# A change to a kernel

A Trainium2 kernel in Tile. Each change is traced through the code before it is run; then its result is given, and at the end why.

## The inputs

From the reference program:

~~~python
D_MODEL = 1024
BATCH = 1
SEQ = 512
DEPTH = 1
N_HEADS = 8
HEAD_DIM = 64
D_ATT = N_HEADS * HEAD_DIM
IDX_HEADS = 8
IDX_DIM = 32
TOPK_MAX = 256
Q_BLOCK = 128
D_RNN = 1024
RNN_BLOCKS = 16
RNN_BW = D_RNN // RNN_BLOCKS
CONV_W = 4
LRU_C = 8.0
D_FF = 2816
EPS = 1e-6
SPLITS = (D_ATT, HEAD_DIM, HEAD_DIM, IDX_HEADS * IDX_DIM, IDX_DIM, IDX_HEADS,
          D_RNN, D_RNN, D_MODEL, D_MODEL)
N_IN = sum(SPLITS)
kernel_name = "hybrid_dsa_rglru_macaron"
_drawn_inputs = setup_inputs
def setup_inputs(seed: int = 0) -> dict:
    key = jax.random.key(seed)
    ks = jax.random.split(key, 24)
    f32 = jnp.float32
    def w(k, shape, fan_in):
        return jax.random.normal(k, shape, f32) * (fan_in ** -0.5)
    def gain(k, shape):
        return 1.0 + 0.01 * jax.random.normal(k, shape, f32)
    u = jax.random.uniform(ks[13], (DEPTH, D_RNN), f32, minval=0.9, maxval=0.999)
    a0 = u ** (1.0 / LRU_C)
    lam = jnp.log(a0) - jnp.log1p(-a0)
    return {
        "x": jax.random.normal(ks[0], (BATCH, SEQ, D_MODEL), f32),
        "ffn1_norm": gain(ks[1], (DEPTH, D_MODEL)),
        "ffn1_wg": w(ks[2], (DEPTH, D_MODEL, D_FF), D_MODEL),
        "ffn1_wu": w(ks[3], (DEPTH, D_MODEL, D_FF), D_MODEL),
        "ffn1_wd": w(ks[4], (DEPTH, D_FF, D_MODEL), D_FF),
        "mix_norm": gain(ks[5], (DEPTH, D_MODEL)),
        "w_in": w(ks[6], (DEPTH, D_MODEL, N_IN), D_MODEL),
        "conv_w": w(ks[7], (DEPTH, CONV_W, D_RNN), CONV_W),
        "conv_b": 0.01 * jax.random.normal(ks[8], (DEPTH, D_RNN), f32),
        "rg_wa": w(ks[9], (DEPTH, RNN_BLOCKS, RNN_BW, RNN_BW), RNN_BW),
        "rg_ba": 0.01 * jax.random.normal(ks[10], (DEPTH, D_RNN), f32),
        "rg_wx": w(ks[11], (DEPTH, RNN_BLOCKS, RNN_BW, RNN_BW), RNN_BW),
        "rg_bx": 0.01 * jax.random.normal(ks[12], (DEPTH, D_RNN), f32),
        "rg_lam": lam,
        "w_att_proj": w(ks[14], (DEPTH, D_ATT, D_MODEL), D_ATT),
        "w_rnn_proj": w(ks[15], (DEPTH, D_RNN, D_MODEL), D_RNN),
        "w_out": w(ks[16], (DEPTH, D_MODEL, D_MODEL), D_MODEL),
        "ffn2_norm": gain(ks[17], (DEPTH, D_MODEL)),
        "ffn2_wg": w(ks[18], (DEPTH, D_MODEL, D_FF), D_MODEL),
        "ffn2_wu": w(ks[19], (DEPTH, D_MODEL, D_FF), D_MODEL),
        "ffn2_wd": w(ks[20], (DEPTH, D_FF, D_MODEL), D_FF),
        "final_norm": gain(ks[21], (D_MODEL,)),
    }
def setup_inputs(seed=0):
    import zlib
    import numpy as np
    out = dict(_drawn_inputs(seed))
    spreads = {}
    factors = {'ffn1_norm': 8.0,
     'mix_norm': 7.183,
     'conv_b': 12.101,
     'rg_ba': 64.0,
     'rg_bx': 64.0,
     'ffn2_norm': 55.463,
     'final_norm': 30.109}
    for name, (base, spread) in spreads.items():
        noise = np.random.default_rng([zlib.crc32(name.encode()), seed]).standard_normal(out[name].shape)
        drawn = base * np.exp(spread * noise) if base else spread * noise
        out[name] = __import__('jax').numpy.asarray(drawn.astype(out[name].dtype))
    for name, factor in factors.items():
        out[name] = (out[name] * factor).astype(out[name].dtype)
    return out
~~~

## The kernel

This version passes the check below. Parts that the changes do not touch are left out, as marked.

~~~python
from contextlib import ExitStack
import numpy as np
import concourse.bass as bass
import concourse.tile as tile
from concourse import mybir
from concourse._compat import with_exitstack
from concourse.masks import make_identity
F32 = mybir.dt.float32
F32R = mybir.dt.float32r
AF = mybir.ActivationFunctionType
ALU = mybir.AluOpType
P = 128
S = 512
D = 1024
KD = D // P
DFF = 2816
KF = DFF // P
# ... lines 18 to 20 left out
QB = 128
NQ = S // QB
# ... lines 23 to 54 left out
V_G1, V_GM, V_G2, V_GF = 0, 8, 16, 24
# ... lines 56 to 64 left out
        self.ready, self.read, self.writer, self.table = {}, {}, {}, None
# ... lines 66 to 76 left out
    def add(self, which, cost, outs, ins):
        start = self.time[which]
        for i in ins:
            start = max(start, self.seen(i, which))
        for o in outs:
            start = max(start, self.ready.get(self.key(o), -1.0), self.read.get(self.key(o), -1.0))
        end = self.time[which] = start + cost
        for i in ins:
            self.read[self.key(i)] = max(end, self.read.get(self.key(i), 0.0))
        for o in outs:
            self.ready[self.key(o)], self.writer[self.key(o)] = end, which
# ... lines 88 to 96 left out
        self.ready[self.key(out)] = self.read[self.key(src)] = self.time["DMA"] + lag
# ... lines 98 to 110 left out
class Stage:
# ... lines 112 to 114 left out
    def add(self, name, engine, dur, needs, fn, lag=0.0, at=0.0):
        needs = [(n, 0.0) if type(n) is str else n for n in needs]
        self.ops[name] = dict(engine=engine, dur=dur, needs=needs, fn=fn, lag=lag, at=at)
    def run(self, free, chain):
# ... lines 119 to 132 left out
        while left:
# ... lines 134 to 149 left out
            for at, name in sorted(starts):
                e = ops[name]["engine"]
                late, since, held = best[e]
# ... lines 153 to 194 left out
    def dma_start(self, out, src, **kw):
        self.plan.copy(out, src, self.which)
        return self.engine.dma_start(out, src, **kw)
# ... lines 198 to 209 left out
def hybrid_kernel(ctx, tc, xt, xrow, vec, w1s, w1u, w1d, wm, wki, wrg, watt, wrnn, wout, w2u, w2d, gf, out):
    nc = tc.nc
    plan = Plan()
    V, A = plan.engine("DVE", nc.vector), plan.engine("ACT", nc.scalar)
    G, T = plan.engine("POOL", nc.gpsimd), plan.engine("PE", nc.tensor)
    Q = plan.engine("SP", nc.sync)
    const = ctx.enter_context(tc.tile_pool(name="const", bufs=1))
# ... lines 217 to 223 left out
    wsp = ctx.enter_context(tc.tile_pool(name="wsp", bufs=3))
    tmp = ctx.enter_context(tc.tile_pool(name="tmp", bufs=4))
    patt = ctx.enter_context(tc.tile_pool(name="patt", bufs=3))
    small = ctx.enter_context(tc.tile_pool(name="small", bufs=4))
# ... lines 228 to 231 left out
    WMAX = KD * P
    mixing, loans = [], []
    def nm(s):
        cnt[0] += 1
        return f"{s}_{cnt[0]}"
    def slot(dt=F32, name="s", last=False):
        if loans and last:
            return loans.pop()
        if mixing:
            plan.free("slot", SLOTS - 2 * COUPLES)
            held = plan.live["slot"]
            spare = [h for h in mixing if plan.key(h) not in held]
            if spare and dt is F32:
                return plan.take("slot", spare[-last])
        return plan.take("whole", plan.take("slot", big.tile([P, S], dt, tag="slot", name=nm(name))))
    def couple(dt=F32, name="c"):
        return plan.take("couple", couples.tile([P, WMAX], dt, tag="couple", name=nm(name)))
    def work(name="t", cols=S):
        return plan.take("tmp", tmp.tile([P, cols], F32, tag="tmp", name=nm(name)))
    def awork(name="a"):
        return patt.tile([P, S], F32, tag="att", name=nm(name))
    def psum(tag="mm"):
        return psp.tile([P, S], F32, tag=tag, name=nm(tag))
    def psaux():
        return psum("aux")
# ... lines 257 to 260 left out
    mean = const.tile([P, P], F32, name="mean")
    epst = const.tile([P, 1], F32, name="epst")
    acc = resid.tile([P, S], F32, name="acc")
    rstd = resid.tile([P, S], F32, name="rstd")
    def col(base, k):
        return vt[:, base + k:base + k + 1]
    def wtiles(cols):
        r = raw.tile([P, WMAX], F32, tag="raw", name=nm("wr"))[:, :cols]
        h = wsp.tile([P, WMAX], F32R, tag="wh", name=nm("wh"))[:, :cols]
        l = wsp.tile([P, WMAX], F32R, tag="wl", name=nm("wl"))[:, :cols]
# ... lines 271 to 274 left out
    def wload(src, cols):
        r, h, l = wtiles(cols)
        Q.dma_start(r, src)
        wsplit(r, h, l)
        return h, l
    def mm3(ps, w, c, y, start, stop):
        h, l = w
        yh, yl = y
        T.matmul(ps, h[:, c], yh, start=start, stop=False)
        T.matmul(ps, h[:, c], yl, start=False, stop=False)
        T.matmul(ps, l[:, c], yh, start=False, stop=stop)
    def gemm(ps, w, ys, ks, first=True, last=True, m=P, since=0, upto=None):
        n = len(ks)
        for i, k in list(enumerate(ks))[since:upto]:
# ... lines 289 to 292 left out
    def square(k, sq, E):
        if E is A:
# ... lines 295 to 304 left out
            plan.drop(sq)
    def norm_tile(k, g, sums=True):
        if sums:
            norm_sum(k)
        yh, yl = slot(F32R, "yh"), slot(F32R, "yl")
        A.activation(yh, x[k], AF.Copy, scale=col(g, k))
        V.scalar_tensor_tensor(yl, x[k], col(g, k), f(yh), op0=ALU.mult, op1=ALU.subtract)
# ... lines 312 to 339 stand in the diff
        yield waits("ACT", pb)
        A.activation(rstd[:, blocks[0] * QB:(blocks[-1] + 1) * QB], pb, AF.Copy)
    def norm_rest(steps):
        for _ in steps:
            pass
    lo, hi = slice(0, HS), slice(HS, S)
    def operand_steps(add, g, soon, free_when):
        moving.update((n, [None] * (KD // 2)) for n in ("n11", "b21", "t2", "t1", "r", "q", "n22"))
        held, pa, pb, pairs, taken = [], {}, {}, {}, []
        def place(name):
            if free_when() and not taken:
                taken.append(True)
                for k in ("pth", "ptl"):
                    t = ptp.tile([P, NQ * S], F32R, tag=k, name=nm("cm"))
                    held.extend(t[:, i * S:(i + 1) * S] for i in range(NQ))
            return held.pop(0) if held and (g != V_G2 or name in ("n11", "b21")) else slot(F32R, "cm")
# ... lines 356 to 364 left out
        def rounding(name, j, src, sign, both):
            def go():
                o = moving[name][j] = place(name)
                A.activation(o[:, lo], src(), AF.Copy, scale=sign)
                if both:
                    A.activation(o[:, hi], src(), AF.Copy, scale=-sign)
            return go
        def operand(name, j, src, needs, sign=1.0):
# ... lines 373 to 382 left out
            else:
                add(key, "POOL", 0.9, [key + "h"], lambda: G.dma_start(moving[name][j][:, hi], src(), accum_op=ALU.add), lag=5.5)
# ... lines 385 to 401 left out
    class Halves:
        def __init__(self, *tiles):
            self.tiles = tiles
        def __getitem__(self, key):
            rows_, c = key
            i, start = divmod(c.start or 0, S)
            return self.tiles[i][rows_, start:(c.stop or WMAX) - i * S]
    class Group:
        pass
    def group(wu, n, j, soon=False, first=True):
# ... lines 412 to 439 left out
        def sums(n=(0, 1)):
# ... lines 441 to 455 left out
    def ffn_up(y, wu, n0, hs, plain, g, waiting=(), given=(), ahead=None, begin=None, early=None, more=None):
# ... lines 457 to 461 left out
        raws, split_, sums, gates = list(given), [], [], []
# ... lines 463 to 469 left out
            h, l = (wsp.tile([P, WMAX], F32R, tag=t, name=nm(t)) for t in ("wh", "wl"))
# ... lines 471 to 488 left out
        units, spare = {}, halves_[KF - plain:]
# ... lines 490 to 501 left out
        at = {step: i for i, step in enumerate(stream)}
        def pair_tile(*ids):
            t = [wsp.tile([P, WMAX], F32R, tag=t, name=nm(t)) for t in ("wh", "wl")]
# ... lines 505 to 671 left out
        def all_products(times, at_, before, waiting, free_when):
# ... lines 673 to 678 left out
                split_.append(tuple(wsp.tile([P, WMAX], F32R, tag=t, name=nm(t)) for t in ("wh", "wl")))
# ... lines 680 to 686 left out
                add(f"wl{d}", "DVE", 1.14, [f"wh{d}"], lambda d=d: V.tensor_sub(split_[d][1], raws[d], f(split_[d][0])))
            for n, (pg, pu_) in enumerate(waiting):
# ... lines 689 to 705 left out
            for d, (n, j) in enumerate(direct):
# ... lines 707 to 712 left out
                if d or not times.get("begun"):
                    pe(f"D{d}.0", 2.72, [f"wl{d}"] + [f"{k}{m}" for k in "gu" for m in range(2) if waiting and n % 2], half(0))
# ... lines 715 to 748 left out
                add(f"wl.{i}", "DVE", 0.61, [f"wh.{i}"], lambda i=i, part=part: V.tensor_sub(part()[1], source(i), f(part()[0])))
# ... lines 750 to 779 left out
                add(f"l{o_}", "DVE", 0.62, [f"r{o_}"], lambda i=i, w=w: V.tensor_sub(units[i][1], ws[w].s2, f(units[i][0])))
# ... lines 781 to 835 left out
            for i in range(len(stream)):
                for n, parts_ in enumerate(ahead(i - len(stream))):
# ... lines 838 to 841 left out
                    for k, (engine, dur, fn, _) in enumerate(parts_):
                        name = f"T{i}.{n}.{k}"
# ... lines 844 to 850 left out
        def first_tiles():
# ... lines 852 to 854 left out
            norm = norm_steps(acc)
            h, l = (wsp.tile([P, WMAX], F32R, tag=t, name=nm(t)) for t in ("wh", "wl"))
# ... lines 857 to 870 left out
            all_products(dict(before=6.8, free=dict(PE=0.0, ACT=0.6, DVE=0.6, POOL=6.4)), dict(x=2.9, s=11.4), 1, waiting,
                         lambda: len(split_) > 3)
        def second_tiles():
            given_, (splits, groups) = early
            raws.extend(given_)
            ws.extend(groups)
            split_.extend(splits)
            norm = norm_steps(acc)
            sums.append(psum("aux"))
            gemm(sums[0], split_[0], y, range(KD), last=False, upto=KD // 2)
            for _ in range(3):
                next(norm)
            gemm(sums[0], split_[0], y, range(KD), first=False, last=False, since=KD // 2, upto=KD - 2)
            norm_rest(norm)
            gemm(sums[0], split_[0], y, range(KD), first=False, since=KD - 2)
            all_products(dict(begun=0.7, free=dict(PE=0.0, ACT=0.0, DVE=-0.5, POOL=0.0)), dict(x=-1.5, s=-1.5), 0, (),
# ... lines 887 to 896 left out
    def block_down(wd, plain, pairs, sums, made=None):
# ... lines 898 to 901 left out
            steps += run_(3, 6) + run_(7) + [(7, x_), (3, x_)] + run_(3, 6, None)
        else:
            steps += run_(3) + [(3, x_), (7, x_)] + run_(7)
        steps += [(4, x_), None] + run_(4)
        index = {s: i for i, s in enumerate(steps)}
        tasks = {}
        def task(i, *fs):
# ... lines 909 to 915 stand in the diff
                if type(i) is not int:
                    Q.dma_start(raws[key][:, :i.shape[-1]], i)
                    return
                late = not made and key in ((4, 0), (4, 1))
                (G if late else Q).dma_start(raws[key], wd[i])
            return [("SP", 0.6, load, False)]
        def unit(i, *srcs, n=None):
            n = n or WMAX // len(srcs)
            cols = n * len(srcs)
            def high():
                units[i // 2] = [wsp.tile([P, WMAX], F32R, tag=t, name=nm(t)) for t in ("wh", "wl")]
                for k, src in enumerate(srcs):
                    A.activation(units[i // 2][0][:, k * n:(k + 1) * n], src(), AF.Copy)
            def low():
                h, l = units[i // 2]
                for k, src in enumerate(srcs):
                    c = slice(k * n, (k + 1) * n)
                    V.tensor_sub(l[:, c], src(), f(h[:, c]))
            return [("ACT", 0.05 + 0.93 * cols / WMAX, high, True), ("DVE", 0.06 + 1.09 * cols / WMAX, low, True)]
# ... lines 935 to 937 left out
        def difference(n):
            ra[n] = two(slot(F32, "cr"))
            V.tensor_sub(ra[n], a(n, hi), b(n, hi))
        def reduced(n):
            if made:
                V.tensor_sub(a(n, hi), a(n, hi), a(n, lo))
            else:
                t = two(slot(F32, "cr"))
                A.activation(t, a(n, lo), AF.Copy, scale=-1.0)
                G.dma_start(a(n, hi), t, accum_op=ALU.add)
        SRC = {1: lambda n: a(n, lo), 5: lambda n: a(n, hi), 6: lambda n: a(n, lo), 3: lambda n: b(n, hi),
               7: lambda n: ra[n], 4: lambda n: a(n, lo), 2: lambda n: b(n, lo)}
        def operand(p, n):
            sign, made_ = -1.0 if p in (1, 3) else 1.0, []
            def high():
                made_.extend((slot(F32R, "ch"), slot(F32R, "cl")))
                for k in range(2):
                    c = (lo, hi)[k]
                    turned[p, 2 * n + k] = tuple(t[:, c] for t in made_)
                A.activation(two(made_[0]), SRC[p](n), AF.Copy, scale=sign)
# ... lines 958 to 967 left out
        def joined_base(n, k, row):
            if n == len(joined):
                joined.append(couple(F32, "sj"))
            Q.dma_start(joined[n][:, k * S:(k + 1) * S], rest(row))
        def joined_add(n, k, src):
            G.dma_start(joined[n][:, k * S:(k + 1) * S], src(), accum_op=ALU.add)
        if made:
            for at, n, k, row in ((-5, 0, 0, 2), (-4, 0, 1, 0), (-3, 1, 0, 2), (-2, 1, 1, 1)):
                task(at, [("SP", 0.6, lambda n=n, k=k, row=row: joined_base(n, k, row), False)])
            for at, n, k, src in ((1, 0, 0, lambda: rest(3)), (2, 1, 0, lambda: rest(0)), (10, 0, 1, lambda: joined[0][:, :S]),
                                  (20, 1, 1, lambda: joined[0][:, S:])):
                task(at, lambda n=n, k=k, src=src: joined_add(n, k, src))
        else:
            parts_ = {}
            def joined_load(row):
                parts_[row] = slot(F32, "sj")
                Q.dma_start(parts_[row], rest(row))
# ... lines 985 to 988 left out
            for at, row in ((-9, 0), (-8, 1), (3, 2), (5, 3)):
                task(at, [("SP", 0.6, lambda row=row: joined_load(row), False)])
            for at, o, m, n in ((20, "w5", 2, 3), (21, 2, 2, 0), (22, 0, 0, "w5"), (23, 1, 1, 0)):
                task(at, lambda o=o, m=m, n=n: joined_sum(o, m, n))
        used = []
        for i in range(0, len(steps), 2):
            st = steps[i]
            p, j = st
            if j == pairs:
                if not made:
                    srcs = [lambda k=k: parts_[k] for k in {1: (0, 1), 5: ("w5", 0), 3: (1, 2), 4: (3,)}[p]]
                    task(i - 4, unit(i, *srcs, n=S))
                    continue
                if p in (5, 7):
                    task(i - 4, unit(i, lambda n=(5, 7).index(p): joined[n]))
# ... lines 1004 to 1006 left out
                task(i - 4, unit(i, lambda key=key, c=src.shape[-1]: raws[key][:, :c], n=src.shape[-1]))
# ... lines 1008 to 1010 left out
            if p in (1, 4, 2):
                key = (p, n)
                used.append([i - 4, key, {1: 0, 2: 1, 4: 3}[p] * (pairs // 2) + n])
                srcs = [lambda key=key: raws[key]]
            elif made:
                key = (p, n)
                used.append([i - 4, key, made[p][n]])
                srcs = [lambda key=key: raws[key]]
            elif p == 7:
                srcs = [lambda n=n, k=k: s3[n][k] for k in range(2)]
            else:
                srcs = [lambda n=n: sums[n]]
            if p == 1:
                task(j, lambda n=n: difference(n))
            if p == 2:
                task(i, lambda n=n: reduced(n))
            if p == 5 and not made:
                def base(n=n):
                    sums.append(couple(F32, "sm"))
                    Q.dma_start(sums[n], blocks(2, n))
                def add(n=n):
                    G.dma_start(sums[n], blocks(3, n), accum_op=ALU.add)
                at = SUMS_AT[n]
                task(at, [("SP", 0.6, base, False)])
                task(at + 3, [("POOL", 1.2, add, False)])
            if p == 7 and not made:
# ... lines 1037 to 1047 stand in the diff
                task(index[5, j] - 3, second)
            if p == 3 and not made:
                def fourth(n=n):
                    G.dma_start(sums[n], blocks(1, n), accum_op=ALU.add)
                task(index[6, j] - 3, fourth)
            before = {1: 6, 6: 6, 7: i - index[5, j] - 1, 4: i - (index[7, j] if made else index[3, j] + 6)}.get(p, 5)
            if p == 6:
                task(i - before - 1, lambda n=n: V.tensor_sub(a(n, lo), b(n, hi), a(n, hi)))
            if p == 4:
                task(i - before - 1, lambda n=n: V.tensor_sub(a(n, lo), b(n, lo), a(n, lo)))
            task(i - before, operand(p, n))
            task(i - 4, unit(i, *srcs))
        used.sort(key=lambda u: u[0])
        for n, (first, key, i) in enumerate(used):
# ... lines 1062 to 1065 left out
            task(at, fetch(key, i))
        def parts_of(t):
            return t if type(t) is list else [("DVE", 0.4, t, False)]
        def tasks_at(i):
            for t in tasks.pop(i, ()):
                for _, _, fn, _ in parts_of(t):
                    fn()
        def take(i):
            return [parts_of(t) for t in tasks.pop(i, ())]
        d.take, d.task = take, task
        d.ends = [{st[0]: i for i, st in way if st} for way in (list(enumerate(steps))[::-1], enumerate(steps))]
        d.steps, d.index, d.tasks, d.tasks_at, d.units, d.turned = steps, index, tasks, tasks_at, units, turned
        return d
    def joined_operands(d, hs):
# ... lines 1080 to 1082 left out
            return [("DVE", 0.35, lambda: V.tensor_sub(o(), m(), n()), False)]
        def operand(p, src, sign=1.0):
            def high():
                t = slot(F32R, "cx")
                d.turned[p, joined_] = t[:, lo], t[:, hi]
                A.activation(t[:, lo], src(), AF.Copy, scale=sign)
                if sign > 0:
                    A.activation(t[:, hi], src(), AF.Copy, scale=-1.0)
            def low():
                h, l = d.turned[p, joined_]
                if sign > 0:
                    G.dma_start(l, src(), accum_op=ALU.add)
# ... lines 1095 to 1100 left out
        for n, parts_ in enumerate(turns_):
            d.task(JOINED_AT + n * JOINED_EVERY, parts_)
    ADDS = {1: [(0, 0, -1)], 5: [(1, 1, 1)], 6: [(1, 0, -1)], 3: [(1, 0, -1)], 7: [(1, 1, 1)], 2: [(0, 0, 1)], 4: [(0, 1, 1)]}
    CHAIN = {6: 1, 7: 1, 4: 1, 3: 5}
    V.memset(mean, 1.0 / D)
    V.memset(epst, EPS)
    make_identity(nc, ident)
    idle_ps, ones = psaux(), nc.const_aps.tensor(1.0, [P, P], F32)
# ... lines 1109 to 1112 left out
    firsts = [(raw.tile([P, WMAX], F32, tag="raw", name=nm("wr")), *(wsp.tile([P, WMAX], F32R, tag=t, name=nm(t)) for t in ("wh", "wl")))
              for _ in range(KD // 2 - 1)]
    firsts.append([couple(dt, "wf") for dt in (F32, F32R, F32R)])
    AH = [ptp.tile([P, NQ * S], F32, tag=k, name=nm("ahead")) for k in ("pth", "ptl")]
# ... lines 1117 to 1130 left out
        warm = small.tile([P, 1], F32, tag="st", name="warm")
# ... lines 1132 to 1161 left out
    sums = []
    d1 = block_down(w1d, PLAIN1, PAIRS1, sums)
# ... lines 1164 to 1167 left out
    def decay():
        zt = slot(F32, "zt")
        z, e, s_, s2 = (zt[:, 8 * i:8 * i + 8] for i in range(4))
        lam = vt[:, V_LAM:V_LAM + 8]
        A.activation(z, lam, AF.Abs)
        A.activation(e, z, AF.Exp, scale=-1.0)
        yield
        V.tensor_scalar(z, e, 2.0, None, op0=ALU.add)
        V.reciprocal(z, z)
        V.tensor_mul(s_, e, z)
        V.tensor_mul(s2, s_, s_)
# ... lines 1179 to 1183 left out
        V.scalar_tensor_tensor(cc, cc, 1.0, s_, op0=ALU.add, op1=ALU.mult)
        V.tensor_scalar(z, lam, -1.0, 0.0, op0=ALU.mult, op1=ALU.max)
        V.scalar_tensor_tensor(cc, cc, 2.0, z, op0=ALU.mult, op1=ALU.add)
        V.tensor_scalar(cc, cc, -8.0, None, op0=ALU.mult)
        V.tensor_scalar(hb, hb, 0.5, None, op0=ALU.mult)
# ... lines 1189 to 1195 left out
    for n, job in enumerate(jobs):
# ... lines 1197 to 1204 left out
    def mixer_fetch():
        if len(mixer_raws) < len(loads_):
            job = loads_[len(mixer_raws)]
            n, m = KD, columns(job)[1]
            r = raw.tile([P, WMAX], F32, tag="raw", name=nm("wr"))
            Q.dma_start(r[:, :n * m], kinds[job[0]](int(job[1:])))
            mixer_raws.append(r)
    def mixer_begin():
# ... lines 1213 to 1219 stand in the diff
                v = lambda t, w: t[:, :n * w].rearrange("p (k c) -> p k c", c=w)
                rv, hv = v(r, m), v(h, P)
                A.activation(hv[:, :, 0:m], rv, AF.Copy)
                A.activation(hv[:, :, m:64], rv[:, :, 0:64 - m], AF.Copy)
            mixer_begun.append((r, h, l))
    def mixer_prepare():
        if len(mixer_ws) < len(mixer_begun):
            n, m = KD, columns(loads_[len(mixer_ws)])[1]
            r, h, l = mixer_begun[len(mixer_ws)]
            if m == P:
                V.tensor_sub(l, r, f(h))
            else:
                v = lambda t, w: t[:, :n * w].rearrange("p (k c) -> p k c", c=w)
                rv, hv = v(r, m), v(h, P)
                V.tensor_sub(hv[:, :, 64:64 + m], rv, f(hv[:, :, 0:m]))
            mixer_ws.append((h, l))
    y, banks1 = [], {}
    steps, index, last = d1.steps, d1.index, len(d1.steps) - TAIL
    firsts1, lasts1 = d1.ends
    xr1, ssr, turned1 = [], const.tile([P, 2 * NQ], F32, name="ssr"), {}
# ... lines 1240 to 1243 left out
    def load_rows(s_, half):
        if not xr1:
            for t in ("pth", "ptl"):
                xr1.append(ptp.tile([P, NQ * S], F32, tag=t, name=nm("xr")).rearrange("p (m c) -> p m c", m=2))
        c = slice(half * S, (half + 1) * S)
        Q.dma_start(xr1[s_][:, :, c], xrow[s_ * HS:(s_ + 1) * HS, c].rearrange("(m p) c -> p m c", m=2))
    def chain1(p, m):
        key = CHAIN.get(p, p), m
        if key not in banks1:
            banks1[key] = psum("aux" if p == 2 else "mm")
        return banks1[key]
    def products1(i, ms=range(2)):
        if steps[i] is None:
            return
        h, l = (t[:, i % 2 * S:(i % 2 + 1) * S] for t in d1.units[i // 2])
        p, j = steps[i]
        sh, sl = d1.turned[p, j]
        starts = p in (1, 2, 5) and i == firsts1[p]
        opens = dict(skip_group_check=p not in (1, 2, 5))
        for m in ms:
            o, th, tl = chain1(p, m), sh[:, m * QB:(m + 1) * QB], sl[:, m * QB:(m + 1) * QB]
            T.matmul(o, th, h, start=starts, stop=False, **opens)
            T.matmul(o, tl, h, start=False, stop=False, **opens)
            T.matmul(o, th, l, start=False, stop=i == lasts1[p], **opens)
    def result1(p, m, s_, half, sign):
        r = rows1(2 * s_ + m, half)
        V.scalar_tensor_tensor(r, chain1(p, m), 0.5 * sign, r, op0=ALU.mult, op1=ALU.add)
    def results1(i):
        st = steps[i]
        if st and i == lasts1[st[0]]:
            for a in ADDS[st[0]]:
                for m in range(2):
                    result1(st[0], m, *a)
    def square_row(m, half):
        A.activation(work("sq"), rows1(m, half), AF.Square, accum_out=ssr[:, half * NQ + m:half * NQ + m + 1])
    def spread_row(m, half):
        u, turned1[m, half] = work("xp"), awork("xq")
        A.copy(bits(u).rearrange("p (k h t) -> p k h t", k=NQ, h=2), bits(rows1(m, half)).rearrange("p (k t h) -> p k h t", k=NQ, h=2))
        nc.sync.dma_start_transpose(bits(turned1[m, half]).rearrange("p (g r) -> p g r", r=QB), bits(u))
    def merge_row(m, half):
        src = bits(turned1.pop((m, half))).rearrange("p (k h r) -> p k r h", k=NQ, h=2)
        for i in range(2):
            to = bits(xs[2 * half + i]).rearrange("p (k r h) -> p k r h", k=2, h=2)
            A.copy(to[:, :, m * QB:(m + 1) * QB, :], src[:, 2 * i:2 * i + 2])
    def upper_half(k):
        y.append((slot(F32R, "yh"), slot(F32R, "yl")))
        A.activation(y[k][0][:, hi], x[k][:, hi], AF.Copy, scale=col(V_GM, k))
# ... lines 1291 to 1310 stand in the diff
        cs = decay()
        turn_ = lasts1[7]
        for i in range(last):
            if i in (turn_ - 1, turn_ + 1):
                for m in range(2):
                    for k in (0, 1) if i < turn_ else (0, 2):
                        products1(i + k, (m,))
            elif i not in (turn_, turn_ + 3):
# ... lines 1319 to 1324 left out
            if i > index[6, 0]:
                next(cs, None)
            for f_, args in late1.pop(i, ()):
                f_(*args)
        results1(last - 1)
        assert not late1
        for m in range(2):
# ... lines 1332 to 1340 stand in the diff
            ends.extend(aux() for _ in range(2))
        for k in range(NQ):
            T.transpose(ends[k // 2][:, (k % 2 * 2 + m) * QB:(k % 2 * 2 + m + 1) * QB], rows1(m, 1)[:, k * QB:(k + 1) * QB], ident)
        if not m:
            return
        for k in range(NQ):
            src, (h, l) = ends[k // 2][:, k % 2 * HS:(k % 2 + 1) * HS], y[NQ + k]
            A.activation(h[:, lo], src, AF.Copy, scale=col(V_GM, NQ + k))
            V.scalar_tensor_tensor(l[:, lo], src, col(V_GM, NQ + k), f(h[:, lo]), op0=ALU.mult, op1=ALU.subtract)
        for t, pt in zip(xs[2:], ends):
            A.activation(t.rearrange("p (k r) -> p k r", k=2)[:, :, :HS], pt.rearrange("p (k r) -> p k r", k=2), AF.Copy)
        plan.drop(*ends)
# ... lines 1353 to 1358 stand in the diff
        r, w = slot(F32, "gr")[:, :2 * P], slot(F32R, "gw")
        h, l = w[:, :2 * P], w[:, 2 * P:]
        G.dma_start(r, wrg[t])
        yield waits("ACT", r)
        A.activation(h, r, AF.Copy)
        yield waits("DVE", h)
        V.tensor_sub(l, r, f(h))
# ... lines 1366 to 1372 left out
    AM, ready = {}, set()
    def aux():
        return plan.take("aux", psaux())
# ... lines 1376 to 1379 left out
    def due(item, slack=None):
        if item[0] is None:
            return True
        which, tiles, na, nt, ns, key, nm, nw, late, nr = item[0]
        now = plan.time["PE"]
# ... lines 1385 to 1387 left out
        if key and key not in ready:
# ... lines 1389 to 1391 left out
        if nw > plan.free("tmp", 4) or nm > plan.free("mm", 4) or na > plan.free("aux", 4) or nt > plan.free("att", 3) or ns > plan.free("slot", SLOTS - 2 * COUPLES):
            return False
        if slack is not None and which != "PE" and plan.time[which] > now + slack * (1 + (which == "ACT") * AS):
            return False
        margin = EARLY if which != "PE" else -late
# ... lines 1397 to 1405 left out
    def masks():
        first = slot(F32, "am")
        G.memset(first[:, :QB], 0.0)
        G.affine_select(out=first[:, :QB], in_=first[:, :QB], pattern=[[-1, QB]], base=0,
                        channel_multiplier=1, compare_op=ALU.is_ge, fill=-NEG)
        yield waits("PE", KI, key="KI")
        steps = [(qb, h) for qb in range(1, NQ) for h in range(8)]
        ams, pls, rls = {}, {}, {}
        for n in range(len(steps) + 4):
            if n >= 4:
                qb, h = steps[n - 4]
                nk = (qb + 1) * QB
                rl = rls.pop((qb, h))
# ... lines 1419 to 1443 left out
            if n < len(steps):
                qb, h = steps[n]
                nk = (qb + 1) * QB
                yield waits("PE", QI[h], aux=1, key=h + 1)
# ... lines 1448 to 1452 left out
    def top_keys():
        for _ in range(1, NQ):
# ... lines 1455 to 1459 left out
            for r in range(TOPK // 8):
                m8 = small.tile([P, 8], F32, tag="m8", name=nm("m8"))
# ... lines 1462 to 1467 left out
    def head(qb, half, j, out, before):
# ... lines 1469 to 1475 left out
        yield waits("PE", QS[h], KL, aux=1)
# ... lines 1477 to 1481 left out
        st = small.tile([P, 4], F32, tag="st", name=nm("st"))
# ... lines 1483 to 1495 left out
        yield waits("ACT", st)
        A.activation(pm[:, :nk], pm[:, :nk], AF.Copy, scale=st[:, 2:3])
        yield waits("PE", pm, aux=1)
# ... lines 1499 to 1517 left out
        yield waits("PE", ptl, aux=1)
# ... lines 1519 to 1560 left out
    def second_weights():
        for pair in AT:
            plan.drop(*pair)
        t = [ptp.tile([P, NQ * S], F32, tag=k, name=nm("ahead")) for k in ("pth", "ptl")]
        raws = [q[:, i * WMAX:(i + 1) * WMAX] for q in t for i in range(2)]
        for i, r in enumerate(raws):
            Q.dma_start(r, w2u[i // 2, i % 2])
# ... lines 1568 to 1575 left out
        for i in (2, 3):
            h, l = couple(F32R, "wh"), couple(F32R, "wl")
            wsplit(raws[i], h, l)
# ... lines 1579 to 1586 left out
        early.extend((raws, (splits, [o for o, *_ in groups])))
        for r in raws[:2]:
            h, l = (wsp.tile([P, WMAX], F32R, tag=t, name=nm(t)) for t in ("wh", "wl"))
# ... lines 1590 to 1594 left out
    made = {p: [scratch.tile([P, WMAX + 16], F32, name=f"w{p}{n}")[:, :WMAX] for n in range(PAIRS2 // 2)] for p in (5, 7, 6, 3)}
    def sums_ahead():
# ... lines 1597 to 1600 left out
        for i in range(len(todo_) + 3):
# ... lines 1602 to 1605 left out
            if i >= 3:
                p, n = todo_[i - 3]
                nc.gpsimd.dma_start(made[p][n], second[p](n), accum_op=ALU.add)
# ... lines 1609 to 1611 left out
    def run_jobs():
# ... lines 1613 to 1615 left out
        for i, job in enumerate(jobs):
            ys, then = uses[job[0]](int(job[1:]))
            n, m = columns(job)
            load, at_ = place_[i]
# ... lines 1620 to 1623 left out
            for k in range(n):
                if i == 0 and k in (0, 2):
                    turn_rows(k // 2)
                if m == P:
                    mm3(ps, ws[load], slice(at_ + k * P, at_ + (k + 1) * P), ys[k], k == 0, k == n - 1)
                else:
                    if k:
                        T.matmul(ps[:m, :], ws[load][0][:, k * P:k * P + m], ys[k][1], start=False, stop=False)
# ... lines 1632 to 1638 stand in the diff
                    mixer_fetch()
                if k in (1, 5) and i > order[f"x{KD - 1}"] + 1 and not turning:
                    next(adding, None)
                if k == 5 and i >= len(jobs) - KD:
                    next(sooner, None)
                if k == n - 1:
                    if load != place_.get(i + 1, (None,))[0]:
# ... lines 1646 to 1652 left out
    wi = const.tile([P, NQ * 8], F32, name="wi")
# ... lines 1654 to 1659 left out
    def index_key(ps):
# ... lines 1661 to 1673 left out
        ready.add("KI")
    def index_query(t):
        def then(ps):
# ... lines 1677 to 1686 left out
            for j in range(4):
                q = QI[4 * t + j]
                for g, src in enumerate((qh, ql, qh, ql)):
                    yield waits("PE", src)
                    Q.dma_start(f(q[32 * g:32 * g + 32, :]), f(src[32 * j:32 * j + 32, :]))
                    yield waits("SP")
                ready.add(4 * t + j + 1)
# ... lines 1694 to 1700 stand in the diff
            if k < KD:
                yield waits("DVE", rstd, tmps=1)
                t = work("yf")
                V.scalar_tensor_tensor(t, x[k], col(V_GM, k), rstd, op0=ALU.mult, op1=ALU.mult)
                if k < COUPLES:
                    yield waits("ACT", t)
                    hl = couple(F32R, "yn")
# ... lines 1708 to 1713 left out
            if k:
                t, h, l = held.pop(0)
# ... lines 1716 to 1719 left out
    def key_value(ps):
        yield waits("DVE", ps, rstd, key="KI", tmps=1)
        kv, kw = work("kv"), joint.pop()
# ... lines 1723 to 1725 left out
        yield waits("PE", kw, aux=1, slots=3, rounded=3)
# ... lines 1727 to 1730 left out
        for b in range(NQ):
            T.transpose(pv[:, b * QB:(b + 1) * QB], kw[:, b * QB:(b + 1) * QB], ident)
# ... lines 1733 to 1737 left out
        blocks = pv.rearrange("p (b c) -> p b c", c=QB)
        pvv = blocks[:, :, 64:128]
# ... lines 1740 to 1743 left out
        V.tensor_scalar(wi.rearrange("p (b c) -> p b c", c=8), blocks[:, :, 32:40], 8 ** -0.5, 32 ** -0.5,
                        op0=ALU.mult, op1=ALU.mult)
        ready.add("wi")
# ... lines 1747 to 1749 left out
    def query(t):
        def then(ps):
# ... lines 1752 to 1754 left out
            for j in range(2):
                A.activation(QS[2 * t + j][o[j], :], ps[o[j], :], AF.Copy, scale=-1.0)
# ... lines 1757 to 1761 left out
            if t == 3:
# ... lines 1763 to 1765 left out
                ready.add("QS")
        return then
    def recurrent(t):
        def then(ps):
# ... lines 1770 to 1793 left out
            yield waits("PE", *xs, rgw[t][1], mm=2)
# ... lines 1795 to 1848 left out
        A.activation(small.tile([P, NQ], F32, tag="st", name=nm("warm"))[:, :1], epst, AF.Sigmoid)
# ... lines 1850 to 1899 left out
        V.scalar_tensor_tensor(m, m, 1.0, ps, op0=ALU.add, op1=ALU.mult)
# ... lines 1901 to 1908 left out
        V.scalar_tensor_tensor(sg, sg, 1.0, ps, op0=ALU.add, op1=ALU.mult)
# ... lines 1910 to 1925 left out
    def output(t):
        def then(ps):
# ... lines 1928 to 1931 left out
            if t < KEPT:
# ... lines 1933 to 1935 left out
                yield waits("PE", to)
# ... lines 1937 to 1952 left out
        for at in ATT:
# ... lines 1954 to 1989 left out
    steps, index, units, turned, tasks_at = d2.steps, d2.index, d2.units, d2.turned, d2.tasks_at
# ... lines 1991 to 2011 left out
        key = CHAIN.get(p, p), m
        if key not in banks:
# ... lines 2014 to 2028 left out
    def rows(m, half):
# ... lines 2030 to 2041 left out
        for half in range(2):
# ... lines 2043 to 2045 left out
    def squares(m, half, ss, E=A):
# ... lines 2047 to 2059 left out
    def norm_root(m):
        ss = norms[m]
        A.activation(ss[:, 3:4], ss[:, 2:3], AF.Sqrt, scale=1.0 / D, bias=ss[:, 1:2])
        rs = norms[m] = st_("rs", "m8")
# ... lines 2064 to 2067 left out
    def scaled(m, E=Q):
        rs, o = norms[m][:, 0:1], [slot(F32, "o") for _ in range(2)]
        A.activation(o[0], rows(m, 0), AF.Copy, scale=rs)
        E.dma_start(out[m * QB:(m + 1) * QB, :S], o[0])
        V.scalar_tensor_tensor(o[1], rows(m, 1), rs, gb[1], op0=ALU.mult, op1=ALU.mult)
        Q.dma_start(out[m * QB:(m + 1) * QB, S:], o[1])
    late, first7, last3 = {}, index[7, 0], lasts_[3]
    then = lambda i, f_, *a: late.setdefault(i, []).append((f_, a))
    for (m, half), at_ in MERGES.items():
# ... lines 2077 to 2087 left out
    with tc.manual_schedule(engines=ENGINES):
# ... lines 2089 to 2109 left out
        V.scalar_tensor_tensor(r, chain(4, 0), 0.5, r, op0=ALU.mult, op1=ALU.add)
# ... lines 2111 to 2114 left out
        V.scalar_tensor_tensor(r, chain(4, 1), 0.5, r, op0=ALU.mult, op1=ALU.add)
# ... lines 2116 to 2119 left out
        rs = norms[0][:, 0:1]
        A.activation(o0, rows(0, 0), AF.Copy, scale=rs)
# ... lines 2122 to 2124 left out
        V.tensor_scalar(o1, o1, rs, None, op0=ALU.mult)
        Q.dma_start(out[:QB, S:], o1)
        norm_root(1)
        o0, o1, rs, c = slot(F32, "o"), slot(F32, "o"), norms[1][:, 0:1], out[QB:2 * QB]
        A.activation(o0, rows(1, 0), AF.Copy, scale=rs)
# ... lines 2130 to 2138 left out
def _layout(i):
    def blocks(d, plain):
        pairs = KF - plain >> 1
        t = d[0].reshape(KF, P, 2, S)
        both = t[plain:].reshape(pairs // 2, 2, 2, P, 2, S).transpose(4, 2, 0, 3, 1, 5).reshape(2 * pairs, P, 2 * S)
        rest = t[:plain].reshape(plain // 2, 2, P, 2, S).transpose(3, 0, 2, 1, 4).reshape(plain, P, 2 * S)
        return np.concatenate([both, rest])
# ... lines 2146 to 2184 left out
~~~

## The check

Each version is built for the chip and then run in the instruction-level simulator with its race detector on. The run must end, and the outputs must be finite and agree with the reference within bounds. A version can fail by a data race, a semaphore race, a deadlock, NaN or inf, wrong values, a read of memory that it has not written, or a refusal by the build. The simulator fills memory that was never written with NaN and refuses most reads of bytes that still belong to an earlier tile. Tile gives a tile its slot at its first write; tiles of one tag take their slots in the order in which the code first writes them, while other ready work may be reordered; a deadlock over slots is found when the kernel is built.

## Change 1, to the kernel above

~~~diff
--- before.py
+++ after.py
@@ -312,28 +312,24 @@
         return yh, yl
     def waits(which, *tiles, aux=0, att=0, slots=0, key=None, mm=0, tmps=0, late=LATE, rounded=0):
         return which, tiles, aux, att, slots, key, mm, tmps, late, rounded
-    def norm_steps(*sums, blocks=range(NQ), total=None):
-        n = len(blocks)
+    def norm_steps(*sums, blocks=range(NQ)):
+        pc, n = psaux(), len(blocks)
+        for i, a in enumerate(sums):
+            if i:
+                yield waits("PE", a)
+            for j, b in enumerate(blocks):
+                T.matmul(pc[:, j * QB:(j + 1) * QB], a[:, b * QB:(b + 1) * QB], mean, start=i + j == 0,
+                         stop=i == len(sums) - 1 and j == n - 1)
+        yield waits("ACT", pc)
         sd = small.tile([P, NQ], F32, tag="st", name=nm("sd"))[:, :n]
-        if total is not None:
-            yield waits("DVE", total)
-            V.tensor_add(sd, total[:, :n], total[:, n:])
-            yield waits("ACT", sd)
-            A.activation(sd, sd, AF.Sqrt, scale=1.0 / D, bias=epst)
-        else:
-            pc = psaux()
-            for i, a in enumerate(sums):
-                if i:
-                    yield waits("PE", a)
-                for j, b in enumerate(blocks):
-                    T.matmul(pc[:, j * QB:(j + 1) * QB], a[:, b * QB:(b + 1) * QB], mean, start=i + j == 0,
-                             stop=i == len(sums) - 1 and j == n - 1)
-            yield waits("ACT", pc)
-            A.activation(sd, pc.rearrange("p (b c) -> p b c", c=QB)[:, :n, 0], AF.Sqrt, bias=epst)
+        A.activation(sd, pc.rearrange("p (b c) -> p b c", c=QB)[:, :n, 0], AF.Sqrt, bias=epst)
         yield waits("DVE", sd)
         rs = small.tile([P, NQ], F32, tag="m8", name=nm("rs"))[:, :n]
         V.reciprocal(rs, sd)
         yield waits("PE", rs, late=0.1)
+        yield from spread_root(rs, blocks)
+    def spread_root(rs, blocks):
+        n = len(blocks)
         pb = psaux()[:, :n * QB]
         for j in range(n):
             T.transpose(pb[:, j * QB:(j + 1) * QB], rs[:, j:j + 1].to_broadcast([P, P]), ident)
@@ -909,7 +905,7 @@
             tasks.setdefault(i, []).extend(fs)
         def blocks(b, n):
             return wd[b * (pairs // 2) + n]
-        units, turned, ra, raws, s3 = {}, {}, {}, {}, {}
+        units, turned, ra, raws, s3, seconds = {}, {}, {}, {}, {}, {}
         def fetch(key, i):
             def load():
                 raws[key] = raw.tile([P, WMAX], F32, tag="raw", name=nm("wr"))
@@ -1037,11 +1033,17 @@
                 def base(n=n, k=0):
                     s3.setdefault(n, []).append(slot(F32, "s3"))
                     Q.dma_start(s3[n][k], blocks(2, n)[:, k * S:(k + 1) * S])
+                def other(n=n, k=0):
+                    seconds[n, k] = slot(F32, "s1")
+                    Q.dma_start(seconds[n, k], blocks(0, n)[:, k * S:(k + 1) * S])
                 def add(n=n, k=0):
-                    G.dma_start(s3[n][k], blocks(0, n)[:, k * S:(k + 1) * S], accum_op=ALU.add)
-                for k in range(2):
-                    task(i + k - 14, lambda base=base, k=k: base(k=k))
-                    task(i + k - 12, lambda add=add, k=k: add(k=k))
+                    V.tensor_add(s3[n][k], s3[n][k], seconds.pop((n, k)))
+                task(i - 14, base)
+                task(i - 13, other)
+                task(i - 6, add)
+                task(i - 12, lambda base=base: base(k=1))
+                task(i - 11, lambda other=other: other(k=1))
+                task(i - 5, lambda add=add: add(k=1))
             if p == 6 and not made:
                 def second(n=n):
                     G.dma_start(sums[n], blocks(0, n), accum_op=ALU.add)
@@ -1213,7 +1215,7 @@
         if len(mixer_begun) < len(loads_):
             n, m = KD, columns(loads_[len(mixer_begun)])[1]
             r = mixer_raws[len(mixer_begun)]
-            h, l = (wsp.tile([P, WMAX], F32R, tag=t, name=nm(t)) for t in ("wh", "wl"))
+            h, l = (wsp.tile([P, WMAX], F32R, tag=t, name=nm(t)) for t in ("wh", "wl")) if m == P else (couple(F32R, "wk"), None)
             if m == P:
                 A.activation(h, r, AF.Copy)
             else:
@@ -1291,20 +1293,21 @@
         V.scalar_tensor_tensor(y[k][1][:, hi], x[k][:, hi], col(V_GM, k), f(y[k][0][:, hi]), op0=ALU.mult, op1=ALU.subtract)
     late1 = {}
     then1 = lambda i, f_, *a: late1.setdefault(i, []).append((f_, a))
-    for i, (s_, half) in zip((1, 2, 8, 14), ((0, 0), (1, 1), (1, 0), (0, 1))):
+    for i, (s_, half) in zip((3, lasts1[1], lasts1[2], firsts1[7]), ((0, 0), (1, 1), (1, 0), (0, 1))):
         then1(i, load_rows, s_, half)
-    for p, s_, half, at in ((2, 0, 0, (2, 4, 8)), (3, 1, 0, (2, 4, 8)), (7, 1, 1, (1, 3, 7))):
+    for p, s_, half, at in ((2, 0, 0, (2, 4, 11)), (3, 1, 0, (2, 4, 10)), (7, 1, 1, (1, 3, 8))):
         for m in range(2):
             then1(lasts1[p] + at[0] + m, spread_row, 2 * s_ + m, half)
             then1(lasts1[p] + at[1] + m, square_row, 2 * s_ + m, half)
             then1(lasts1[p] + at[2] + m, merge_row, 2 * s_ + m, half)
     for k in range(KD // 2):
-        then1(lasts1[3] + 10 + k, lambda k=k: y.append(norm_tile(k, V_GM, False)))
-        then1(lasts1[7] + 8 + k // 2, upper_half, k + KD // 2)
+        then1(lasts1[7] + 2 + k, lambda k=k: y.append(norm_tile(k, V_GM, False)))
     for n in range(RAWS):
         then1(index[4, 3 + 2 * n] - 4, mixer_fetch)
-    then1(index[4, 4], mixer_begin)
-    then1(index[4, 4], mixer_prepare)
+    for j in (4, 6):
+        then1(index[4, j], mixer_begin)
+        then1(index[4, j], mixer_prepare)
+    then1(index[4, 6], lambda: A.activation(small.tile([P, 4], F32, tag="st", name=nm("root"))[:, :1], epst, AF.Sqrt))
     with tc.manual_schedule(engines=ENGINES):
         assert min(d1.tasks) >= 0
         plan.clear()
@@ -1332,9 +1335,15 @@
             for i in range(last, len(steps)):
                 products1(i, (m,))
             result1(4, m, *ADDS[4][0])
-            square_row(m, 1)
-        mixer_begin()
-        mixer_prepare()
+            if not m:
+                square_row(0, 1)
+                for k in range(KD // 2, KD):
+                    upper_half(k)
+        square_row(1, 1)
+        sd, rs1 = (small.tile([P, NQ], F32, tag=t, name=nm("rs")) for t in ("st", "m8"))
+        V.tensor_add(sd, ssr[:, :NQ], ssr[:, NQ:])
+        A.activation(sd, sd, AF.Sqrt, scale=1.0 / D, bias=epst)
+        V.reciprocal(rs1, sd)
     ends = []
     def turn_rows(m):
         if not ends:
@@ -1353,6 +1362,7 @@
         for t in ("pth", "ptl"):
             q = ptp.tile([P, NQ * S], F32R, tag=t, name=nm("QI"))
             QI.extend(q[:, j * S:(j + 1) * S] for j in range(4))
+        ready.add("rows")
     rgw, turning = {}, []
     def gate_weights(t):
         yield waits("PE", slots=2, rounded=1)
@@ -1632,7 +1642,7 @@
                     T.matmul(ps[:64 + m, :], ws[load][0][:, k * P:k * P + 64 + m], ys[k][0], start=k == 0, stop=k == n - 1)
                     if not k:
                         T.matmul(ps[:m, :], ws[load][0][:, k * P:k * P + m], ys[k][1], start=False, stop=False)
-                if k == 1 and not at_:
+                if k == 1 + (not i) and not at_:
                     mixer_begin()
                 if k == 3 and not at_:
                     mixer_prepare()
@@ -1694,7 +1704,8 @@
             plan.drop(qh, ql)
         return then
     def normalize():
-        yield from norm_steps(total=ssr)
+        yield waits("PE", rs1, key="rows", late=0.1)
+        yield from spread_root(rs1, range(NQ))
         ready.add("norm")
         held = []
         for k in range(KD + 1):
~~~

### Trace

**Step 1. Inventory.**
- `norm_steps`: the `total` branch goes and the tail becomes `spread_root`. Touches PSUM `aux` and `small` tags `st`, `m8`.
- `block_down`: new dict `seconds`.
- p == 7: each `s3` sum becomes two SP loads and a DVE add instead of an accumulating POOL DMA. One more `slot` tile per half.
- `mixer_begin`: a narrow job uses `couple(F32R, "wk")` and `None`, not a `wh`/`wl` pair.
- Tail: `upper_half` for k = 4..7 after m = 0; `sd`, `rs1` computed there.
- `turn_rows`: `ready.add("rows")`. `run_jobs`: first `mixer_begin` at k = 2. `normalize`: waits for `rs1` and key `rows`.

**Step 2. norm_steps.** Do callers counting yields still line up? `norm_steps(acc)` has one sum, so its first `next` issues four matmuls and stops at ACT; then DVE, PE, and ACT inside `spread_root`. That is the old non-total sequence. `first_tiles` and `second_tiles` see identical stops. `rs` and `blocks` are both supplied to `spread_root`. The unchanged matmul flags set start only on i + j == 0 and stop only on the final one.

**Step 3. s3 by hand.** Take step i of p = 7 for one n. At i-14 `base` appends s3[n][0]; at i-13 `other` sets seconds[n,0]; at i-12 s3[n][1]; at i-11 seconds[n,1]. At i-6 and i-5 the adds pop those keys. `unit` reads both at i-4. Each `def` binds n by default and the lambdas bind the function, so no later n leaks in. Both loads fill [128, 512] F32; the add is F32, SBUF, VectorE: legal. The value is block 2 plus block 0, as before. A DMA's data is complete only with its full semaphore count, per the Trainium skill's DMA page; Tile generates the wait for DVE since both operands are tracked tiles.

**Step 4. Are slots exhausted?** Second-operand tiles live about seven steps, two per two steps, so roughly seven more are live in the middle of the 3/7 runs. At the same time four `norm_tile` calls, eight slots, move from lasts1[3]+10 to lasts1[7]+2, and four `upper_half` calls, eight more, move past the last s3 reader. SLOTS is in left-out lines, so no total can be formed. A shortage is fatal only if the last uses of every older slot wait, through data, slots or the fixed engine order, for the blocked load. The visible trade frees about as many as it takes; this remains a residual risk.

**Step 5. Row loads.** Does every load precede its first result? (0,0) at step 3 serves p = 1 at lasts1[1]. (1,1) at lasts1[1] serves p = 5 and 7. (1,0) at lasts1[2] serves 6 and 3. (0,1) at firsts1[7] serves only 4. Is 2 before 6? `reduced`, tasked at p == 2, rewrites a(n, hi) with a(n, lo), and p == 6 then forms `b(n, hi) - a(n, hi)` into a(n, lo); that data flow puts 2 first. The start of the step list is left out, so lasts1[5] after lasts1[1] is not directly visible, though `results1(last - 1)` after the loop indicates results trail by one step.

**Step 6. Late keys.** `assert not late1` demands keys below `last`. The special cases for `turn_` match `(4, x_), None, run_(4)`: turn_+1, +2, then (4,0) at turn_+3. So index[4,6] = turn_+9 with run_(4) in order. The new merge ends at turn_+8+1 = turn_+9. The old code placed `upper_half` at turn_ + 8 + 3//2 = turn_+9 and met the assertion. The new maximum equals the old.

**Step 7. att slots, three.** Group 2 spreads at L2+2,+3 and merges at L2+11,+12. Group 3 spreads at L3+2,+3. Run 3, with its extra step, lies between, so L3 is at least L2+11 and its spread L2+13: clear. Group 3 merges at L3+10,+11. With `run_(3) + [(3, x_), (7, x_)] + run_(7)` and ten pairs, L7 = L3+11, so those merges end at L7 and group 7 spreads at L7+1: two live. Ten pairs is inferred from one joined step.

**Step 8. Reads of x and y.** `norm_tile` for k = 0..3 at L7+2..+5 needs half 0 of all four rows: rows 0,1 merged by L2+12 and rows 2,3 by L7. `upper_half(4..7)` needs rows 2,3 of half 1, merged at L7+8 and +9, inside the loop. y has length 4 by then, so `y[k]` with k = 4 hits the tile just appended. `turn_rows` fills the low halves later. Complete.

**Step 9. Mixer tiles.** At index[4,4] and index[4,6] one begin and one prepare each; the removed tail pair balances the counts. Raws are fetched from index[4,3]-4 and index[4,5]-4, both earlier if RAWS is at least 2. Could the second wh/wl block? With three wsp slots it may wait for unit (4,6)/(4,7), whose last reads may be in the m = 1 tail. Those matmuls need units and `turned` operands already issued and no later ACT or DVE work; `result1(4, 0)` only reads the other bank. PE drains and ACT proceeds, so no cycle.

**Step 10. The couple.** h is [128, 1024] F32R. Columns 0:m, m:64 and 64:64+m are written; matmuls read 0:64+m of `ws[load][0]`, never the `None`. Couple slots at that point come from tiles, such as `sm`, whose readers were issued earlier. Could a `yn` couple be written before wk's last read? `normalize` cannot begin until `rows`, at k = 2 of job 0, and still needs transpose, copy and DVE work before its first couple. The job order and COUPLES are left out, so this is not closed to the last trip.

**Step 11. rs1.** Are all eight columns of `ssr` written? Half 0: rows 0,1 and 2,3 in the loop. Half 1: rows 2,3 in the loop, row 0 after m = 0, row 1 just before the add. The scale 1/D plus `epst` under Sqrt and then a reciprocal equals the old arithmetic. `rs1` sits in `m8`, four slots; `top_keys` tiles need index results, which need `rstd`, which is made from rs1, so they follow its read. The dummy Sqrt reads written `epst` and its `st` tile has no reader.

**Step 12. Key `rows`.** It is added on m = 1 after `plan.drop(*ends)`. `ready` is assigned before run_jobs calls the closure. Job 0 reaches k = 2 without needing rstd, since its matmuls read y, so the gate opens. It also keeps `spread_root`'s bank out of the period with two `ends` banks.

**Step 13. Weighing.** No definite fault appears. The riskiest new access is the DVE read of `seconds.pop((n, k))`; it is closed by `task(i - 13, other)` preceding `task(i - 6, add)` with tracked tiles. The remaining doubt is a slot or couple deadlock whose pool sizes are in lines left out. The forecast is a pass.

Verdict before the run: it passes the check (chance of passing: 80 in 100).

### Result

The version passed the check.

## Why change 1 passed

A near version read memory that it had not written, or went out of bounds:

~~~text
RuntimeError: Attempt to read data for sbuf tensor s3_548_3192 (id: 505) accessed memory that's potentially conflicting with
  - cl_551_3208 (line 246, id: 508)
~~~

From that version to this one:

~~~diff
--- before.py
+++ after.py
@@ -906,5 +906,5 @@
         def blocks(b, n):
             return wd[b * (pairs // 2) + n]
-        units, turned, ra, raws, s3 = {}, {}, {}, {}, {}
+        units, turned, ra, raws, s3, seconds = {}, {}, {}, {}, {}, {}
         def fetch(key, i):
             def load():
@@ -1035,8 +1035,8 @@
                     Q.dma_start(s3[n][k], blocks(2, n)[:, k * S:(k + 1) * S])
                 def other(n=n, k=0):
-                    s3[n].append(slot(F32, "s1"))
-                    Q.dma_start(s3[n][-1], blocks(0, n)[:, k * S:(k + 1) * S])
+                    seconds[n, k] = slot(F32, "s1")
+                    Q.dma_start(seconds[n, k], blocks(0, n)[:, k * S:(k + 1) * S])
                 def add(n=n, k=0):
-                    V.tensor_add(s3[n][k], s3[n][k], s3[n].pop(k + 1))
+                    V.tensor_add(s3[n][k], s3[n][k], seconds.pop((n, k)))
                 task(i - 14, base)
                 task(i - 13, other)
~~~

The easiest place to break is the bookkeeping of each half's two loads, because `base(k=1)` runs between `other` and both adds. In the passing version `seconds[n, k] = slot(F32, "s1")` keeps the second operands out of `s3[n]`. That list therefore holds exactly two tiles, and `s3[n][k]` is the tile `base` has just appended.

In the near version the calls at i-14, i-13, i-12 and i-11 grow the list to s3, s1, s3, s1. At i-12 `Q.dma_start(s3[n][k], ...)` with k = 1 therefore writes index 1, the first s1 tile. The new s3 tile at index 2 gets no write. At i-6, `pop(k + 1)` removes index 1, and the unwritten tile moves to index 1. At i-5, `V.tensor_add(s3[n][k], ...)` reads it.

The message reports a read of `s3_548_3192` that potentially conflicts with `cl_551_3208`; likely this is that unwritten tile. The rule comes from the check: the simulator refuses most reads of bytes that still belong to an earlier tile. With the keyed dict each half has its own load, `tensor_add` sums blocks 2 and 0, and Tile orders DVE after both DMAs.

The trace in hindsight. The forecast was right. Step 3 decided it: it listed the two list entries and the two keyed entries by step and matched each pop to its key. What the near version gets wrong is the list index that the second `base` load uses; its pops remove the intended tiles.

Step 4 is false where it says the four `upper_half` calls "move past the last s3 reader". The old place, `lasts1[7] + 8 + k // 2`, was already past it, since p = 7 units are tasked at i - 4. That move frees nothing while the seconds are live, so "frees about as many as it takes" is unsupported. By step 7's own count, L7 = L3+11, the old `norm_tile` place `lasts1[3] + 10` is L7-1, which is also past the last s3 reader, so that move frees nothing then either.

Steps 5, 7, 9 and 10 rested on left-out step lists, PAIRS1, RAWS, job order or COUPLES. The pass settles, for the build and simulator, the open doubts over slot and couple deadlock and the first wk tile. It settles nothing about the chip.

To carry over. When an accumulating DMA is split into two loads and an add, run the interleaved appends, indices and pops in task order, and check that every tile the add reads was the target of a load.
